# Row-expert schedule in run_experts: new row plan, finer interleaving of dots and row sums, coefficient transpose moved to mid-group

A Trainium2 kernel in raw Bass, reviewed for correctness before it was run.

## The reference

~~~python
import math
import jax, jax.numpy as jnp
from jax import lax
import numpy as np
D_MODEL = 1024
BATCH = 1
SEQ = 1024
DEPTH = 1
ROPE_THETA = 500000.0
NORM_EPS = 1e-6
NEG_INF = -1e30
BLK = 128
A_HEADS = 8
HEAD_DIM = 64
A_ROT_DIM = HEAD_DIM // 4
DIL_PATTERNS = ((128, 1), (512, 4), (2048, 16))
A_WIDTH = A_HEADS * HEAD_DIM
B_HEADS = 8
MLA_Q_RANK = 256
MLA_KV_RANK = 128
MLA_NOPE = 64
MLA_ROPE = 32
MLA_V = 64
B_WIDTH = B_HEADS * MLA_V
MIX_WIDTH = A_WIDTH + B_WIDTH
IN_SPLITS = (A_WIDTH, A_WIDTH, A_WIDTH, MLA_Q_RANK, MLA_KV_RANK, MLA_ROPE)
IN_WIDTH = sum(IN_SPLITS)
PEER_HEADS = 8
PEER_NKEYS = 128
PEER_EXPERTS = PEER_NKEYS * PEER_NKEYS
PEER_QDIM = 256
PEER_TOPK = 16
PEER_CHUNK = 128
kernel_name = "hybrid_dilated_mla_peer_layer"
def rmsnorm(x, g):
    xf = x.astype(jnp.float32)
    y = xf * lax.rsqrt(jnp.mean(xf * xf, axis=-1, keepdims=True) + NORM_EPS)
    return (y * g.astype(jnp.float32)).astype(x.dtype)
def rope(x, pos, rot_dim):
    half = rot_dim // 2
    inv = ROPE_THETA ** (-jnp.arange(half, dtype=jnp.float32) / half)
    ang = pos.astype(jnp.float32)[..., None] * inv
    cos = jnp.cos(ang)[:, :, None, :]
    sin = jnp.sin(ang)[:, :, None, :]
    xr = x[..., :rot_dim].astype(jnp.float32)
    x1, x2 = xr[..., :half], xr[..., half:]
    rot = jnp.concatenate([x1 * cos - x2 * sin, x2 * cos + x1 * sin], axis=-1).astype(x.dtype)
    return jnp.concatenate([rot, x[..., rot_dim:]], axis=-1)
def dilated_window_attention(q, k, v, window, dilation):
    b, s, h, e = q.shape
    span = window // dilation
    L = s // dilation
    nb = -(-L // BLK)
    Lp = nb * BLK
    def to_sub(t):
        t = t.reshape(b, L, dilation, h, e).transpose(0, 2, 1, 3, 4)
        return jnp.pad(t, ((0, 0), (0, 0), (0, Lp - L), (0, 0), (0, 0)))
    def band(t):
        t = jnp.pad(t, ((0, 0), (0, 0), (BLK, 0), (0, 0), (0, 0))).reshape(b, dilation, nb + 1, BLK, h, e)
        return jnp.concatenate([t[:, :, :-1], t[:, :, 1:]], axis=3)
    qb = to_sub(q).reshape(b, dilation, nb, BLK, h, e)
    kb = band(to_sub(k))
    vb = band(to_sub(v))
    scores = jnp.einsum('bdnqhe,bdnkhe->bdnhqk', qb, kb).astype(jnp.float32) * (e ** -0.5)
    qi = jnp.arange(BLK)[:, None]
    kj = jnp.arange(2 * BLK)[None, :]
    dist = qi + BLK - kj
    kpos = (jnp.arange(nb)[:, None, None] - 1) * BLK + kj[None]
    valid = (dist >= 0)[None] & (dist <= span)[None] & (kpos >= 0)
    scores = jnp.where(valid[None, None, :, None], scores, NEG_INF)
    m = jnp.max(scores, axis=-1, keepdims=True)
    p = jnp.exp(scores - m)
    den = jnp.sum(p, axis=-1)
    o = jnp.einsum('bdnhqk,bdnkhe->bdnqhe', p, vb.astype(jnp.float32))
    o = o / den.transpose(0, 1, 2, 4, 3)[..., None]
    lse = (m[..., 0] + jnp.log(den)).transpose(0, 1, 2, 4, 3)
    o = o.reshape(b, dilation, Lp, h, e)[:, :, :L].transpose(0, 2, 1, 3, 4).reshape(b, s, h, e)
    lse = lse.reshape(b, dilation, Lp, h)[:, :, :L].transpose(0, 2, 1, 3).reshape(b, s, h)
    return o, lse
def causal_attention_blocked(q, k, v):
    b, s, h, e = q.shape
    ev = v.shape[-1]
    nb = s // BLK
    scale = e ** -0.5
    qb = q.reshape(b, nb, BLK, h, e).transpose(1, 0, 2, 3, 4)
    kpos = jnp.arange(s)
    vf = v.astype(jnp.float32)
    def one_block(args):
        qblk, i = args
        sc = jnp.einsum('bqhe,bkhe->bhqk', qblk, k).astype(jnp.float32) * scale
        qpos = i * BLK + jnp.arange(BLK)
        sc = jnp.where(kpos[None, :] <= qpos[:, None], sc, NEG_INF)
        p = jax.nn.softmax(sc, axis=-1)
        return jnp.einsum('bhqk,bkhe->bqhe', p, vf)
    o = lax.map(one_block, (qb, jnp.arange(nb)))
    return o.transpose(1, 0, 2, 3, 4).reshape(b, s, h, ev)
def peer(hn, w_pq, sub_keys, u_emb, v_emb):
    b, s, d = hn.shape
    t = hn.reshape(b * s, d)
    q = (t @ w_pq).reshape(-1, PEER_HEADS, 2, PEER_QDIM // 2).astype(jnp.float32)
    sc = jnp.einsum('thpc,hpnc->thpn', q, sub_keys.astype(jnp.float32))
    vals, idx = lax.top_k(sc, PEER_TOPK)
    cand = vals[:, :, 0, :, None] + vals[:, :, 1, None, :]
    best, flat = lax.top_k(cand.reshape(cand.shape[0], PEER_HEADS, PEER_TOPK * PEER_TOPK), PEER_TOPK)
    i1 = jnp.take_along_axis(idx[:, :, 0], flat // PEER_TOPK, axis=-1)
    i2 = jnp.take_along_axis(idx[:, :, 1], flat % PEER_TOPK, axis=-1)
    expert = i1 * PEER_NKEYS + i2
    gate = jax.nn.softmax(best, axis=-1)
    nc = t.shape[0] // PEER_CHUNK
    def one_chunk(args):
        tc, ec, gc = args
        u_sel = u_emb[ec]
        act = jax.nn.gelu(jnp.einsum('td,thkd->thk', tc, u_sel).astype(jnp.float32), approximate=False)
        return jnp.einsum('thk,thkd->td', (act * gc).astype(tc.dtype), v_emb[ec])
    out = lax.map(one_chunk, (t.reshape(nc, PEER_CHUNK, d),
                              expert.reshape(nc, PEER_CHUNK, PEER_HEADS, PEER_TOPK),
                              gate.reshape(nc, PEER_CHUNK, PEER_HEADS, PEER_TOPK)))
    return out.reshape(b, s, d)
def setup_inputs(seed: int = 0) -> dict:
    key = jax.random.key(seed)
    ks = jax.random.split(key, 17)
    nrm = lambda k, shape, scale: jax.random.normal(k, shape, jnp.float32) * scale
    gain = lambda k, shape: 1.0 + 0.02 * jax.random.normal(k, shape, jnp.float32)
    x = jax.random.normal(ks[0], (BATCH, SEQ, D_MODEL), jnp.float32)
    offset = jax.random.randint(ks[1], (BATCH, 1), 0, 1024, dtype=jnp.int32)
    positions = (jnp.arange(SEQ, dtype=jnp.int32)[None, :] + offset).astype(jnp.int32)
    return {
        "x": x,
        "positions": positions,
        "g_mix": gain(ks[2], (DEPTH, D_MODEL)),
        "w_in": nrm(ks[3], (DEPTH, D_MODEL, IN_WIDTH), D_MODEL ** -0.5),
        "g_cq": gain(ks[4], (DEPTH, MLA_Q_RANK)),
        "w_uq": nrm(ks[5], (DEPTH, MLA_Q_RANK, B_HEADS * (MLA_NOPE + MLA_ROPE)), MLA_Q_RANK ** -0.5),
        "g_ckv": gain(ks[6], (DEPTH, MLA_KV_RANK)),
        "w_ukv": nrm(ks[7], (DEPTH, MLA_KV_RANK, B_HEADS * (MLA_NOPE + MLA_V)), MLA_KV_RANK ** -0.5),
        "w_out": nrm(ks[8], (DEPTH, MIX_WIDTH, D_MODEL), MIX_WIDTH ** -0.5),
        "g_ffn": gain(ks[9], (DEPTH, D_MODEL)),
        "w_pq": nrm(ks[10], (DEPTH, D_MODEL, PEER_HEADS * PEER_QDIM), D_MODEL ** -0.5),
        "sub_keys": nrm(ks[11], (DEPTH, PEER_HEADS, 2, PEER_NKEYS, PEER_QDIM // 2), (PEER_QDIM // 2) ** -0.5),
        "u_emb": nrm(ks[12], (DEPTH, PEER_EXPERTS, D_MODEL), D_MODEL ** -0.5),
        "v_emb": nrm(ks[13], (DEPTH, PEER_EXPERTS, D_MODEL), PEER_HEADS ** -0.5),
        "g_final": gain(ks[14], (D_MODEL,)),
    }
def reference(x, positions, g_mix, w_in, g_cq, w_uq, g_ckv, w_ukv, w_out, g_ffn,
              w_pq, sub_keys, u_emb, v_emb, g_final):
    b, s, _ = x.shape
    offs = np.cumsum(IN_SPLITS)[:-1].tolist()
    h = x
    for l in range(DEPTH):
        hn = rmsnorm(h, g_mix[l])
        proj = hn @ w_in[l]
        qa, ka, va, cq, ckv, kr = jnp.split(proj, offs, axis=-1)
        qa = rope(qa.reshape(b, s, A_HEADS, HEAD_DIM), positions, A_ROT_DIM)
        ka = rope(ka.reshape(b, s, A_HEADS, HEAD_DIM), positions, A_ROT_DIM)
        va = va.reshape(b, s, A_HEADS, HEAD_DIM)
        outs, lses = [], []
        for window, dilation in DIL_PATTERNS:
            o_i, lse_i = dilated_window_attention(qa, ka, va, window, dilation)
            outs.append(o_i)
            lses.append(lse_i)
        wts = jax.nn.softmax(jnp.stack(lses, axis=0), axis=0)
        o_a = jnp.einsum('pbsh,pbshe->bshe', wts, jnp.stack(outs, axis=0)).astype(h.dtype)
        qm = (rmsnorm(cq, g_cq[l]) @ w_uq[l]).reshape(b, s, B_HEADS, MLA_NOPE + MLA_ROPE)
        q_m = jnp.concatenate([qm[..., :MLA_NOPE], rope(qm[..., MLA_NOPE:], positions, MLA_ROPE)], axis=-1)
        kv = (rmsnorm(ckv, g_ckv[l]) @ w_ukv[l]).reshape(b, s, B_HEADS, MLA_NOPE + MLA_V)
        k_rope = rope(kr[:, :, None, :], positions, MLA_ROPE)
        k_m = jnp.concatenate([kv[..., :MLA_NOPE],
                               jnp.broadcast_to(k_rope, (b, s, B_HEADS, MLA_ROPE))], axis=-1)
        o_m = causal_attention_blocked(q_m, k_m, kv[..., MLA_NOPE:]).astype(h.dtype)
        mixed = jnp.concatenate([o_a.reshape(b, s, A_WIDTH), o_m.reshape(b, s, B_WIDTH)], axis=-1)
        h = h + mixed @ w_out[l]
        h = h + peer(rmsnorm(h, g_ffn[l]), w_pq[l], sub_keys[l], u_emb[l], v_emb[l])
    return rmsnorm(h, g_final)
_drawn_inputs = setup_inputs
def setup_inputs(seed=0):
    import zlib
    import numpy as np
    out = dict(_drawn_inputs(seed))
    spreads = {}
    factors = {'g_mix': 4.135, 'g_cq': 7.603, 'g_ckv': 4.954, 'g_final': 8.261, 'g_ffn': 8.0}
    for name, (base, spread) in spreads.items():
        noise = np.random.default_rng([zlib.crc32(name.encode()), seed]).standard_normal(out[name].shape)
        drawn = base * np.exp(spread * noise) if base else spread * noise
        out[name] = __import__('jax').numpy.asarray(drawn.astype(out[name].dtype))
    for name, factor in factors.items():
        out[name] = (out[name] * factor).astype(out[name].dtype)
    return out
~~~

## The kernel before

This version passed the check below.

Parts that the change does not touch are left out, as marked.

~~~python
from contextlib import ExitStack
import concourse.bass as bass
from concourse import mybir
P = 128
SEQ = 1024
D = 1024
NT = SEQ // P
KD = D // P
BANK = 512
HA, EA, ROT_A = 8, 64, 16
HM, NOPE, ROPE, VM = 8, 64, 32, 64
EM = NOPE + ROPE
QR, KR = 256, 128
WA = HA * EA
IN_W = 3 * WA + QR + KR + ROPE
UQ_W = HM * EM
UKV_W = HM * (NOPE + VM)
C_AT = 3 * WA
KV_AT = C_AT + QR
KR_AT = KV_AT + KR
MQ, MK, MV = 0, HM * EM, 2 * HM * EM
SM_W = 2 * HM * EM + HM * VM
NF = ROPE // 2
EPS = 1e-6
PH, NKEY, PQ, TOPK = 8, 128, 256, 16
HALFQ = PQ // 2
RUN = [TOPK // (a + 1) for a in range(TOPK)]
RUN_AT = [sum(RUN[:a]) for a in range(TOPK)]
NC_ = sum(RUN)
NEXP = NKEY * NKEY
UNITS, UNIT, PIECES = 7, 64, 4
T0 = UNITS * UNIT
TD = SEQ - T0
GT = (T0 + P - 1) // P
FT = T0 // P
NDT = NT - FT
HALF_AT = T0 % P
CH = 2
PRE = 16
PRE_STEP, PRE_AT = 8, 3
ACT_BANKS = (TD + BANK - 1) // BANK
ACT_COLS = TD // ACT_BANKS
TWO_PI_HI = 6.28125
TWO_PI_LO = 1.9353071795864769e-3
ROUND = 12582912.0
BIG = 1e30
ONE = 1
LOWEST = -3.0e38
f32 = mybir.dt.float32
f32r = mybir.dt.float32r
# ... lines 51 to 53 left out
ALU = mybir.AluOpType
ACT = mybir.ActivationFunctionType
AX = mybir.AxisListType.X
# ... lines 57 to 85 left out
class Core:
    def __init__(self, nc, ctx, ins, out):
        self.nc, self.i, self.out = nc, ins, out
        self.sb = lambda name, shape, dt=f32, c=ctx: c.enter_context(nc.sbuf_tensor(name, shape, dt))
        self.ps = ctx.enter_context(nc.psum_tensor("psum", [P, 8, BANK], f32))
# ... lines 91 to 93 left out
        self.act_own, self.dve_own = (ctx.enter_context(nc.semaphore(n)) for n in ("act_own", "dve_own"))
        dram = lambda name, shape: nc.dram_tensor(name, shape, f32, kind="Internal").ap()
# ... lines 96 to 103 left out
    def scope(self, ctx):
        sb = lambda name, shape, dt=f32: ctx.enter_context(self.nc.sbuf_tensor(name, shape, dt))
        sem = lambda name: ctx.enter_context(self.nc.semaphore(name))
# ... lines 107 to 109 left out
def project_in(core, heads_a, heads_m, mask, mask_in):
    nc, ps, res = core.nc, core.ps, core.res
    I = core.i
    with ExitStack() as ctx:
# ... lines 114 to 122 left out
        ang = sb("ang", [P, NT, NF])
        turn = sb("turn", [P, NT, NF])
        trig = sb("trig", [P, 2, NT, NF])
        ss = sb("ss", [P, 2])
# ... lines 127 to 149 left out
        SLOTS = 4
        PER = 16
        def width(c):
            return min(BANK, IN_W - c * BANK)
        x_v = I["x"].rearrange("b (i p) d -> p (b i) d", p=P)
        w_v = I["w_in"].rearrange("l (k p) n -> p (l k) n", p=P)
        LAST = NT // 2 - 1
# ... lines 157 to 196 left out
        def _(act):
            own = Own(act, core.act_own)
            with nc.allow_non_contiguous_dma(reason="gains and positions as columns"):
                act.dma_start(g_mix[:, :], column(I["g_mix"][0], KD)).then_inc(mix_in, 16)
                act.dma_start(pos_i[:, :], I["positions"].rearrange("b (i p) -> p (b i)", p=P)).then_inc(small_in, 16)
# ... lines 202 to 438 left out
def attend(core, mixT, mask, nat_a, nat_m, w_out, w_out_in):
    nc, ps = core.nc, core.ps
    PAIRS_A, PAIRS = HA // 2, (HA + HM) // 2
    STEPS = PAIRS * NT
    UNITS = 2 * STEPS
    OUT_BANK = 6
    with ExitStack() as ctx:
# ... lines 446 to 536 left out
        def _(pe):
            def turn_head(p, n):
                k, z, half = pieces(p)[n]
                N = pieces_before(p) + n
# ... lines 541 to 550 left out
            def scores(s):
                p, i = s // NT, s % NT
                nk = (i + 1) * P
                if i == 0:
                    pe.wait_ge(head_copied, pieces_before(p) + len(pieces(p)) // 2)
                if i == NT // 2:
                    pe.wait_ge(head_copied, pieces_before(p + 1))
# ... lines 558 to 562 left out
                for c in range(0, nk, BANK):
                    w = min(BANK, nk - c)
                    for k in range(2):
# ... lines 566 to 568 left out
                        if c + w == nk:
                            last.then_inc(score_done, 1)
            def turn(s, k, f):
                b, nb = fills(s)[f]
                if f == 0:
# ... lines 574 to 690 left out
def project_out(core, mix, w_out, w_out_in, hn_hi, hn_lo, w_raw, keys, pq_in):
    nc, ps, res = core.nc, core.ps, core.res
    with ExitStack() as ctx:
# ... lines 694 to 713 left out
        LAST = NT // 2 - 1
# ... lines 715 to 723 left out
        def _(sp):
# ... lines 725 to 734 left out
            for k in range(2):
                sp.wait_ge(row_sent[k], 16 * len(range(k, GT, 2)))
            sp.wait_ge(h_sent, 16 * NT)
            sp.wait_ge(pq_in, 32)
        @block.tensor
        def _(pe):
# ... lines 741 to 748 left out
            def turn_hidden(n, k):
# ... lines 750 to 754 left out
                last.then_inc(hnT_done, 1)
            def pair(n, first, last):
                multiply(n, 0)
                if not first:
# ... lines 759 to 765 left out
        def _(act):
# ... lines 767 to 775 left out
            def copy_hi(n, k):
                act.wait_ge(full_ready, ONE + n * 2 + k + 1)
                act.sem_inc(held, 1)
                nc.scalar.activation(hn_hi[:, :, slice((n * 2 + k) * P, (n * 2 + k + 1) * P)], full[:, k, :, :], ACT.Copy
                                     ).then_inc(hi_ready, 1)
            def pair(n, first, last):
                norms(n, 0)
                if not first:
# ... lines 784 to 790 left out
        def _(dve):
# ... lines 792 to 812 left out
            def low(n, k):
                dve.wait_ge(hi_ready, ONE + n * 2 + k + 1)
                at = slice((n * 2 + k) * P, (n * 2 + k + 1) * P)
                nc.vector.tensor_tensor(hn_lo[:, :, at], full[:, k, :, :], hn_hi[:, :, at].bitcast(f32), ALU.subtract
                                        ).then_inc(lo_ready, 1)
            def pair(n, first, last):
                add(n, 0)
                if not first:
# ... lines 821 to 833 left out
def route(core, hn_hi, hn_lo, w_raw, keys, slotT, eid, eidT, sgate):
    nc, ps = core.nc, core.ps
    NS = PH * TOPK
    QT = 4
    NQ = NT // QT
    HALF = TOPK // 2
    NEAR = [HALF // (a + 1) for a in range(HALF)]
    NEAR_AT = [sum(NEAR[:a]) for a in range(HALF)]
    NN = sum(NEAR)
    with ExitStack() as ctx:
# ... lines 844 to 1148 left out
        def _(dve):
# ... lines 1150 to 1177 left out
            def look(h, q):
                if not isinstance(h, int) or h * NQ + q >= 2:
                    dve.wait_ge(found_ready, ONE + h * NQ + q - 1)
                for z in range(2):
                    c = (NN, NC_)[z]
                    nc.vector.tensor_tensor(
# ... lines 1184 to 1187 left out
                        ALU.is_equal).then_inc(hit_ready, 1)
            def total(h, q):
                dve.wait_ge(found_ready, ONE + h * NQ + q + 1)
                near_f, far = (founds[z][:, :, :, :] for z in range(2))
# ... lines 1192 to 1215 left out
            def finish_keys(h):
# ... lines 1217 to 1224 left out
                for z in range(2):
                    own.mark(nc.vector.tensor_copy(slot[:, z, :, bass.ds(h * TOPK, TOPK)], key_i[:, z, :, :]))
            def head(h, b, first=False, split_next=True):
                for z in range(2):
                    dve.wait_ge(sc_out, ONE + h * 2 + z + 1)
# ... lines 1230 to 1236 left out
                    if not first:
                        (finish_gates, finish_keys)[z](h - 1)
                if not first:
                    dve.wait_ge(number_ready, ONE + h)
                own.mark(nc.vector.tensor_scalar(top_key[:, 0, :, :], top_u[:, 0, :, :], float(NKEY), None, ALU.mult))
# ... lines 1242 to 1253 left out
                own.restart()
            head(0, 0, first=True)
            with dve.Fori(0, NH2 - 1) as it:
                head(it * 2 + 1, 1)
# ... lines 1258 to 1263 left out
class Lead:
    def __init__(self, core, ctx):
        nc = core.nc
        self.hn_in, self.u_hi_ready, self.u_lo_ready = (ctx.enter_context(nc.semaphore(x)) for x in (
            "hn_in", "u_hi_ready_e", "u_lo_ready_e"))
        self.u_in, self.v_in, self.last_sent = ([ctx.enter_context(nc.semaphore(f"{x}{c}")) for c in range(2)]
                                                for x in ("u_in", "v_in", "last_sent"))
        sb = lambda name, shape, dt=f32: ctx.enter_context(nc.sbuf_tensor(name, shape, dt, side="right"))
# ... lines 1272 to 1285 left out
def spread_gates(core, slotT, outer):
    nc, ps = core.nc, core.ps
    OCT = 8
    TU = BANK // NKEY
    NB = OCT // TU
    BUFS = 2
    PS_BUFS = 4
    EDGES = [0, *range(P - HALF_AT, TD + 1, P)]
    NOCT = TD // OCT
    ON_ACT = 6
    LEAD = 8
    with ExitStack() as ctx:
        sb, new_sem = core.scope(ctx)
        made = []
        def sem(name):
            made.append(new_sem(name))
            return made[-1]
        with nc.sbuf_tensor("gates1", [P, NKEY, P], f32, side="right") as gates1:
            pass
        lead = Lead(core, outer)
        gates = [ctx.enter_context(nc.sbuf_tensor("gates0", [P, NKEY, P], f32, side="right")), gates1]
        one2 = sb("one2", [P, BUFS, NKEY, OCT], bf16)
        first = sb("first", [P, BUFS, OCT, NKEY])
        second = sb("second", [P, BUFS, OCT, NKEY])
        iota_f = core.iota
# ... lines 1311 to 1324 left out
        def _(sp):
            dst = core.scr_g.rearrange("j i t -> i j t")
            for tile in range(NDT - 1):
                a, b = EDGES[tile], EDGES[tile + 1]
                sp.wait_ge(gates_out, b // OCT)
                sp.dma_start(dst[:, :, a:b], gates[tile % 2][:, :, 0:b - a]).then_inc(sent[tile % 2], 16)
            assert NDT % 2 == 1
            sp.wait_ge(sent[1], 16 * (NDT // 2))
            sp.dma_start(lead.u_raw[:, 0, :], core.i["uT"][0]).then_inc(lead.u_in[0], 16)
# ... lines 1334 to 1343 left out
        def _(dve):
# ... lines 1345 to 1349 left out
            for n in range(NOCT):
# ... lines 1351 to 1358 left out
                for t in range(OCT):
                    at = n * OCT + t
                    nc.vector.tensor_scalar(first[:, b, t, :], iota_f[:, :], flat[:, 0, at:at + 1], flat[:, 2, at:at + 1],
                                            ALU.is_equal, ALU.mult).then_inc(first_ready, 1)
                dve.wait_ge(ones_ready, n + 1)
# ... lines 1364 to 1368 left out
        def _(pe):
            for n in range(NOCT):
# ... lines 1371 to 1375 left out
                for t in range(OCT):
                    slot = ps[:, bank + t // TU, :].rearrange("p (i t) -> p t i", t=TU)[:, t % TU, :]
                    last = nc.tensor.matmul(slot, first[:, b, t, :], second[:, b, t, :], start=True, stop=True)
                last.then_inc(spread_done, 1)
        @block.scalar
# ... lines 1381 to 1390 left out
                if at == 0:
                    need(act, sent[tile % 2], 16 * (tile // 2))
                act.wait_ge(spread_done, n + 1)
                nc.scalar.activation(
                    gates[tile % 2][:, :, at:at + OCT].rearrange("p j (u t) -> p j u t", u=NB),
                    ps[:, bank:bank + NB, :].rearrange("p u (j t) -> p j u t", t=TU), ACT.Copy).then_inc(gates_out, 1)
            widen(0)
            for n in range(NOCT):
                if n + 1 < NOCT:
                    widen(n + 1)
                else:
                    for c in range(CH):
                        lead.copy_u(nc, act, c)
                copy_out(n)
            act.wait_ge(gates_out, NOCT)
            act.dma_start(core.scr_g.rearrange("j i t -> i j t")[:, LEAD:, EDGES[-2]:], gates[0][:, LEAD:, :]
                          ).then_inc(lead.last_sent[1], 16)
    return lead
def plan(first, rate, most):
    total = UNITS * UNIT
    turn, wrote = [], []
    u_by, v_by = [0] * first, [0] * first
    while v_by[-1] < total:
        g, u, v = len(u_by), u_by[-1], v_by[-1]
        if len(turn) < UNITS and u >= (len(turn) + 1) * UNIT and len(wrote) >= PIECES * len(turn):
            turn.append(g)
        ready = sum(UNIT for t in turn if t < g) - v
        nv = min(ready, rate if u == total else rate // 8 * 4 + 4)
        nu = min(total - u, most, rate - nv)
        while len(wrote) * (UNIT // PIECES) < v + nv:
            wrote.append(g)
        u_by.append(u + nu)
        v_by.append(v + nv)
    return u_by, v_by, turn, wrote
def run_experts(core, eid, eidT, sgate, lead):
    nc, ps = core.nc, core.ps
    NG = NKEY // CH
    FILLS = KD
    ACTS, COLS = ACT_BANKS, ACT_COLS
    OUT_AT, OUT_PAIRS = 2, 2
    SUM_AT = 6
    NS = UNITS * UNIT
    STRIPS = 4
    ROWS = UNIT // STRIPS
    WIDE = P // STRIPS
    PIECE = ROWS // PIECES
    STRIP = (STRIPS * PIECE + 1) * WIDE
    U_RING, V_RING = 4, 8
    u_by, v_by, TURN, WROTE = plan(1, 15, 12)
    assert len(u_by) <= NG
    while len(u_by) < NG:
        u_by.append(NS)
        v_by.append(NS)
    CLOSE = [next(g for g in range(NG) if v_by[g] >= (x + 1) * UNIT) + 1 for x in range(UNITS)]
    early_units = [x for x in range(UNITS) if CLOSE[x] + 2 < NG]
    late_units = [x for x in range(UNITS) if x not in early_units]
    assert len(late_units) <= 1
    in_loop = [x for x in range(UNITS) if x == 0 or CLOSE[x - 1] + 3 < NG]
    TILES = [(P - HALF_AT, 0), *((P, P - HALF_AT + i * P) for i in range(NDT - 1))]
    with ExitStack() as ctx:
        sb, new_sem = core.scope(ctx)
        made = []
        def sem(name):
            made.append(new_sem(name))
            return made[-1]
        late = lambda name, shape, dt=f32: ctx.enter_context(nc.sbuf_tensor(name, shape, dt, side="right"))
        hn_hi, hn_lo, u_raw, u_hi, u_lo, v_raw = (lead.hn_hi, lead.hn_lo, lead.u_raw, lead.u_hi, lead.u_lo,
                                                  lead.v_raw)
        hn_in, u_in, v_in, last_sent = lead.hn_in, lead.u_in, lead.v_in, lead.last_sent
        u_hi_ready, u_lo_ready = lead.u_hi_ready, lead.u_lo_ready
        w = sb("w", [P, CH, TD])
# ... lines 1462 to 1468 left out
        junk = late("junk_e", [P, D], bf16)
        dots, coef, coefT = late("dots", [P, 2, UNIT]), late("coef", [P, 2, P]), late("coefT", [P, UNIT])
        strip = late("strip", [P, 2, STRIP])
        tail_in, tail_zero, early_in, gain_in, unit_sent, y_sent, rest_in = (sem(x) for x in (
# ... lines 1473 to 1481 left out
        out_done, added, dot_ready, row_gelu, coef_ready = (sem(x) for x in (
            "out_done", "added", "dot_ready", "row_gelu", "coef_ready"))
        coef_turned, coefT_ready, strip_zero, strip_ready, sums_done, sums_added = (sem(x) for x in (
            "coef_turned", "coefT_ready", "strip_zero", "strip_ready", "sums_done", "sums_added"))
        acc_turned, rest_added = sem("acc_turned"), sem("rest_added")
        clear_counts(nc, made)
# ... lines 1488 to 1492 left out
        def place(n):
            return n // PRE_STEP if n % PRE_STEP == PRE_AT and n // PRE_STEP < PRE else None
        def reals(n):
            return sum(place(m) is None for m in range(n))
        def before(n):
            n -= CH
            while n >= 0 and place(n) is not None:
                n -= CH
            return n
        def turns(g):
            return [x for x in range(UNITS) if g == TURN[x]]
        def closes(g):
            return [x for x in early_units if g == CLOSE[x]]
# ... lines 1506 to 1508 left out
        def _(sp):
            out_v = core.out.rearrange("b (i p) d -> p (b i) d", p=P)
            def load_u(g, c):
                n = g * CH + c
                if g < NG and place(n) is None:
                    if before(n) >= 0:
                        sp.wait_ge(u_hi_ready, reals(before(n)) + 1)
                        sp.wait_ge(u_lo_ready, reals(before(n)) + 1)
                    sp.dma_start(u_raw[:, c, :], core.i["uT"][n]).then_inc(u_in[c], 16)
            def load_gate(g, c):
                if g < NG:
                    need(sp, w_hi_ready, (g - 1) * CH + c + 1)
                    need(sp, w_lo_ready, (g - 1) * CH + c + 1)
                    sp.dma_start(w[:, c, :], core.scr_g[g * CH + c]).then_inc(gate_in[c], 16)
            def load_early(g, c):
                k = place(g * CH + c)
                if g < NG and k is not None:
                    need(sp, w_ready, (k - 1) * PRE_STEP + PRE_AT + 1 if k else 0)
                    sp.dma_start(early[:, :], core.scr_act[k]).then_inc(early_in, 16)
            def load_v(g, c):
                if g < NG:
                    need(sp, v_hi_ready, (g - 1) * CH + c + 1)
                    need(sp, v_lo_ready, (g - 1) * CH + c + 1)
                    sp.dma_start(v_raw[:, c, :], v_v[g * CH + c]).then_inc(v_in[c], 16)
            def load_rows(x):
                if x < UNITS:
                    need(sp, dot_ready, (x - 1) * UNIT)
                    src = core.scr_rows[x % 2 * UNIT:(x % 2 + 1) * UNIT, x // 2, :]
                    for h in range(2):
                        sp.dma_start(rows[h * UNIT:(h + 1) * UNIT, x % 2, :], src).then_inc(rows_in[x % 2], 16)
            def load_tail(x):
                if x < UNITS:
                    sp.wait_ge(tail_zero, 1)
                    need(sp, unit_sent, 16 * STRIPS * x)
                    for k in range(STRIPS):
                        at = x % 2 * UNIT + k * ROWS
                        sp.dma_start(tail[k * WIDE:k * WIDE + ROWS, :], core.scr_h[at:at + ROWS, x // 2, :]
                                     ).then_inc(tail_in, 16)
            def store_unit(x):
                sp.wait_ge(y_ready, x + 1)
                for k in range(STRIPS):
                    at = x % 2 * UNIT + k * ROWS
                    sp.dma_start(out_v[at:at + ROWS, x // 2, :], tail[k * WIDE:k * WIDE + ROWS, :]
                                 ).then_inc(unit_sent, 16)
# ... lines 1553 to 1570 left out
            sp.dma_start(gain[:, :], core.i["g_final"].rearrange("(o d) -> o d", o=1).to_broadcast([P, D])
                         ).then_inc(gain_in, 16)
            for g in range(NG):
                load_v(g + 1, 0)
                load_v(g + 1, 1)
# ... lines 1576 to 1580 left out
                load_u(g + 3, 1)
                for x in turns(g):
                    load_rows(x + 2)
                for x in closes(g - 3):
                    load_tail(x + 1)
                for x in closes(g - 2):
                    store_unit(x)
            sp.wait_ge(dot_ready, NS)
            for x, (n, at) in enumerate(TILES):
                sp.dma_start(rest(x)[0:n, :], core.scr_h[P - n:, FT + x, :]).then_inc(rest_in, 16)
# ... lines 1591 to 1599 left out
        def _(pool):
# ... lines 1601 to 1604 left out
            def gather_u(n):
                x, k = n // UNIT, n % UNIT
                need(pool, dot_ready, n - U_RING + 1)
                pool.indirect_dma_start(u_ring[:, n % U_RING, :], None, core.i["u_rows"],
                                        bass.IndirectOffsetOnAxis(eid[:, x // 2, x % 2, k:k + 1], 0)
                                        ).then_inc(u_row_in[n % U_RING], 16)
            def gather_v(m):
                x, t = m // UNIT, m % UNIT % STRIPS * ROWS + m % UNIT // STRIPS
                need(pool, sums_done, (m - V_RING) // STRIPS + 1)
                col = x % 2 * UNIT + t
                pool.indirect_dma_start(v_ring[:, m % V_RING, :], None, core.i["v_rows"],
                                        bass.IndirectOffsetOnAxis(eidT[:, x // 2, col:col + 1], 0)
                                        ).then_inc(v_row_in[m % V_RING], 16)
            u = v = 0
            for g in range(1, NG):
                nu, nv = u_by[g] - u_by[g - 1], v_by[g] - v_by[g - 1]
                for e in range(nu + nv):
                    if (u - u_by[g - 1]) * (nu + nv) <= e * nu and u < u_by[g]:
                        gather_u(u)
                        u += 1
# ... lines 1625 to 1628 left out
        def _(pe):
            def activations(g, c):
                n = g * CH + c
                if g >= NG or place(n) is not None:
                    return
                pe.wait_ge(u_hi_ready, reals(n) + 1)
# ... lines 1635 to 1637 left out
                for a in range(ACTS):
                    for m, (x, y, j) in enumerate(terms):
                        last = nc.tensor.matmul(ps[:, a, 0:COLS], x[:, c, j, :], y[:, j, a * COLS:(a + 1) * COLS],
                                                start=m == 0, stop=m == len(terms) - 1)
                last.then_inc(act_done, 1)
            def out(g, fills):
                b = g % 2
                pe.wait_ge(w_hi_ready, (g + 1) * CH)
                pe.wait_ge(w_lo_ready, (g + 1) * CH)
                pe.wait_ge(v_hi_ready, (g + 1) * CH)
                pe.wait_ge(v_lo_ready, (g + 1) * CH)
                for f in fills:
                    F = g * FILLS + f
                    need(pe, added, F - OUT_PAIRS + 1)
                    terms = [(x, y, c) for c in range(CH) for x, y in ((v_hi, w_hi), (v_hi, w_lo), (v_lo, w_hi))]
                    for m, (x, y, c) in enumerate(terms):
                        for a in range(ACTS):
                            last = nc.tensor.matmul(ps[:, OUT_AT + F % OUT_PAIRS * 2 + a, 0:COLS],
                                                    x[:, c, f * P:(f + 1) * P], y[:, b, c, a * COLS:(a + 1) * COLS],
                                                    start=m == 0, stop=m == len(terms) - 1)
                    last.then_inc(out_done, 1)
            def turn_coef(g, x):
                F = g * FILLS
                need(pe, added, F - OUT_PAIRS + 1)
                pe.wait_ge(coef_ready, x + 1)
                nc.tensor.transpose(ps[:, OUT_AT + F % OUT_PAIRS * 2, 0:P], coef[:, x % 2, :], core.ident[:, :]
                                    ).then_inc(coef_turned, 1)
                pe.wait_ge(coefT_ready, x + 1)
            def sums(q):
                x, i = q // ROWS, q % ROWS
                p = q // PIECE
                if i == 0:
                    need(pe, sums_added, x)
                if q % PIECE == 0:
                    pe.wait_ge(strip_ready, p + 1)
                for k in range(STRIPS):
                    n = q * STRIPS + k
                    pe.wait_ge(v_row_in[n % V_RING], 16 * (n // V_RING + 1))
                for half in range(2):
                    for k in range(STRIPS):
                        n = q * STRIPS + k
                        at = (k * PIECE + i % PIECE) * WIDE + WIDE - 1 - i
                        last = nc.tensor.matmul(ps[k * WIDE:(k + 1) * WIDE, SUM_AT + half, :],
                                                strip[:, p % 2, at:at + WIDE],
                                                v_ring[:, n % V_RING, half * BANK:(half + 1) * BANK],
                                                start=i == 0, stop=i == ROWS - 1)
                last.then_inc(sums_done, 1)
            nexts = [0]
            def catch_up(rows_by):
                while (nexts[0] + 1) * STRIPS <= rows_by:
                    sums(nexts[0])
                    nexts[0] += 1
            def turn_acc(x):
                n, at = TILES[x]
                if x == 0:
                    pe.wait_ge(added, NG * FILLS)
                need(pe, rest_added, x - 2)
                for j in range(KD):
                    last = nc.tensor.transpose(ps[0:n, x % 3 * 2 + j // 4, j % 4 * P:(j % 4 + 1) * P],
                                               acc[:, j, at:at + n], core.ident[:, :])
                last.then_inc(acc_turned, 1)
            pe.wait_ge(hn_in, 32)
            activations(0, 0)
            activations(0, 1)
            for g in range(NG):
                activations(g + 1, 0)
                catch_up(v_by[g - 1] if g else 0)
                for x in turns(g):
                    turn_coef(g, x)
                out(g, range(FILLS // 2))
                activations(g + 1, 1)
                catch_up((v_by[g - 1] + v_by[g]) // 2 if g else 0)
                out(g, range(FILLS // 2, FILLS))
            catch_up(NS)
            for x in range(NDT):
                turn_acc(x)
        def order(x, dense):
            return UNITS + x if dense else x
        @block.scalar
        def _(act):
            def copy_u(g, c):
                n = g * CH + c
                if g < NG and place(n) is None:
                    act.wait_ge(u_in[c], 16 * sum(place(m) is None for m in range(c, n + 1, CH)))
                    if before(n) >= 0:
                        act.wait_ge(act_done, reals(before(n)) + 1)
                    nc.scalar.activation(u_hi[:, c, :, :], u_raw[:, c, :].rearrange("p (j e) -> p j e", e=P),
                                         ACT.Copy).then_inc(u_hi_ready, 1)
            def gelu(g, c):
                if g < NG and place(g * CH + c) is None:
                    act.wait_ge(act_done, reals(g * CH + c) + 1)
                    nc.scalar.activation(ps[:, 0:ACTS, 0:COLS], ps[:, 0:ACTS, 0:COLS], ACT.Gelu).then_inc(gelu_ready, 1)
            def copy_w(g, c):
                if g < NG:
                    act.wait_ge(w_ready, g * CH + c + 1)
                    need(act, out_done, (g - 1) * FILLS)
                    nc.scalar.activation(w_hi[:, g % 2, c, :], w[:, c, :], ACT.Copy).then_inc(w_hi_ready, 1)
            def copy_v(g, c):
                act.wait_ge(v_in[c], 16 * (g + 1))
                need(act, out_done, g * FILLS)
                nc.scalar.activation(v_hi[:, c, :], v_raw[:, c, :], ACT.Copy).then_inc(v_hi_ready, 1)
            def unit_gelu(x):
                act.wait_ge(dot_ready, (x + 1) * UNIT)
                nc.scalar.activation(dots[:, x % 2, :], dots[:, x % 2, :], ACT.Gelu).then_inc(row_gelu, 1)
            def chunk(g, c):
# ... lines 1743 to 1761 left out
            chunk(0, 1)
            for g in range(NG):
                for x in turns(g):
                    unit_gelu(x)
                copy_v(g, 0)
# ... lines 1767 to 1780 left out
        def _(dve):
            own = Own(dve, core.dve_own)
            def split_u(g, c):
                if g < NG and place(g * CH + c) is None:
                    dve.wait_ge(u_hi_ready, reals(g * CH + c) + 1)
                    nc.vector.tensor_tensor(u_lo[:, c, :, :], u_raw[:, c, :].rearrange("p (j e) -> p j e", e=P),
                                            u_hi[:, c, :, :].bitcast(f32), ALU.subtract).then_inc(u_lo_ready, 1)
            def gated(g, c):
                if g < NG:
                    dve.wait_ge(gate_in[c], 16 * (g + 1))
                    if place(g * CH + c) is not None:
# ... lines 1792 to 1797 left out
            def split_w(g, c):
                if g < NG:
                    dve.wait_ge(w_hi_ready, g * CH + c + 1)
                    nc.vector.tensor_tensor(w_lo[:, g % 2, c, :], w[:, c, :], w_hi[:, g % 2, c, :].bitcast(f32),
# ... lines 1802 to 1806 left out
            def add(g, f):
                if g < 0:
                    return
                F = g * FILLS + f
                dve.wait_ge(out_done, F + 1)
                at = OUT_AT + F % OUT_PAIRS * 2
                into = acc[:, f, :].rearrange("p (a t) -> p a t", a=ACTS)
                if g == 0:
                    nc.vector.tensor_copy(into, ps[:, at:at + 2, 0:COLS]).then_inc(added, 1)
                else:
                    need(dve, added, F - FILLS + 1)
                    nc.vector.tensor_tensor(into, ps[:, at:at + 2, 0:COLS], into, ALU.add).then_inc(added, 1)
            def dot(n):
                x, k = n // UNIT, n % UNIT
                if k == 0:
                    dve.wait_ge(rows_in[x % 2], 32 * (x // 2 + 1))
                dve.wait_ge(u_row_in[n % U_RING], 16 * (n // U_RING + 1))
                u = u_ring[:, n % U_RING, :]
                nc.vector.tensor_tensor_reduce(out=u, in0=u, in1=rows[:, x % 2, :], scale=1.0, scalar=0.0,
                                               op0=ALU.mult, op1=ALU.add, accum_out=dots[:, x % 2, k:k + 1]
                                               ).then_inc(dot_ready, 1)
            def some_dots(g, a, b):
                if g:
                    n = u_by[g] - u_by[g - 1]
                    for d in range(n * a // 14, n * b // 14):
                        dot(u_by[g - 1] + d)
            def coefficients(x):
                dve.wait_ge(row_gelu, x + 1)
                need(dve, coef_turned, x - 1)
                twice = lambda t: t.rearrange("p (o k) -> p o k", o=1).to_broadcast([P, 2, UNIT])
                nc.vector.tensor_tensor(coef[:, x % 2, :].rearrange("p (h k) -> p h k", h=2), twice(dots[:, x % 2, :]),
                                        twice(sgate[:, x // 2, x % 2, :]), ALU.mult).then_inc(coef_ready, 1)
            def take_coef(g, x):
                at = OUT_AT + g * FILLS % OUT_PAIRS * 2
                dve.wait_ge(coef_turned, x + 1)
                need(dve, strip_ready, x * PIECES)
                for h in range(2):
                    half = slice(h * UNIT, (h + 1) * UNIT)
                    own.mark(nc.vector.tensor_copy(coefT[half, :], ps[half, at, half]))
                own.sync()
                dve.sem_inc(coefT_ready, 1)
            def write_strip(g):
                for p in range(UNITS * PIECES):
                    if WROTE[p] == g:
                        b = p % PIECES
                        if p == 0:
                            dve.wait_ge(strip_zero, 1)
                        dve.wait_ge(coefT_ready, p // PIECES + 1)
                        need(dve, sums_done, (p - 1) * PIECE)
                        nc.vector.tensor_copy(
                            strip[:, p % 2, WIDE - 1:STRIP - 1:WIDE].rearrange("p (q r) -> p q r", q=STRIPS),
                            coefT[:, :].rearrange("p (q m) -> p q m", q=STRIPS)[:, :, b * PIECE:(b + 1) * PIECE]
# ... lines 1859 to 1874 left out
                n = TILES[x][0] if dense else P
                dve.wait_ge(ss_ready, o + 1)
                nc.vector.tensor_scalar(norm_ss[0:n, o:o + 1], norm_ss[0:n, o:o + 1], 1.0 / D, EPS, ALU.mult, ALU.add
                                        ).then_inc(ms_ready, 1)
            def scale(x, dense):
                o = order(x, dense)
                n = TILES[x][0] if dense else P
                y = rest(x)[0:n, :] if dense else tail[:, :]
                dve.wait_ge(rms_ready, o + 1)
                own.link(nc.vector.reciprocal(norm_r[0:n, o:o + 1], norm_r[0:n, o:o + 1]))
                nc.vector.scalar_tensor_tensor(out=y, in0=y, scalar=norm_r[0:n, o:o + 1], in1=gain[0:n, :],
                                               op0=ALU.mult, op1=ALU.mult).then_inc(y_ready, 1)
            gated(0, 0)
            split_u(1, 0)
            split_w(0, 0)
            gated(0, 1)
            split_u(1, 1)
            split_w(0, 1)
            H = FILLS // 2
            for g in range(NG):
                add(g - 1, FILLS - 1)
                write_strip(g)
                some_dots(g, 0, 2)
                split_v(g, 0)
                split_v(g, 1)
                for x in turns(g):
                    coefficients(x)
                some_dots(g, 2, 6)
                gated(g + 1, 0)
                split_u(g + 2, 0)
                split_w(g + 1, 0)
                for x in closes(g):
                    close(x)
                for x in turns(g):
                    take_coef(g, x)
                for f in range(H):
                    add(g, f)
                some_dots(g, 6, 14)
                gated(g + 1, 1)
                split_u(g + 2, 1)
                split_w(g + 1, 1)
                for x in closes(g - 1):
                    mean(x, False)
                for f in range(H, FILLS - 1):
                    add(g, f)
                for x in closes(g - 2):
                    if x == 0:
                        dve.wait_ge(gain_in, 16)
                    scale(x, False)
            add(NG - 1, FILLS - 1)
            for x in late_units:
                close(x)
            for x in range(NDT):
                add_rest(x)
                if x:
                    mean(x - 1, True)
                    scale(x - 1, True)
                else:
                    for y in late_units:
                        mean(y, False)
                        scale(y, False)
            mean(NDT - 1, True)
            scale(NDT - 1, True)
def layer(nc, ins, out):
    with ExitStack() as ctx, ExitStack() as outer:
        core = Core(nc, ctx, ins, out)
        with ExitStack() as mid:
# ... lines 1942 to 1944 left out
            right = lambda name, shape: att.enter_context(nc.sbuf_tensor(name, shape, f32, side="right"))
# ... lines 1946 to 1956 left out
            hn_hi, hn_lo = (hidden.enter_context(nc.sbuf_tensor(n, [P, KD, SEQ], f32r, side="right"))
                            for n in ("hn_hi", "hn_lo"))
            w_raw = hidden.enter_context(nc.sbuf_tensor("w_raw", [P, KD, PQ], f32, side="right"))
            keys = hidden.enter_context(nc.sbuf_tensor("keys", [P, 2, 2, HALFQ], f32, side="right"))
            pq_in = outer.enter_context(nc.semaphore("pq_in"))
            clear_counts(nc, (pq_in,))
            project_out(core, mix, w_out, w_out_in, hn_hi, hn_lo, w_raw, keys, pq_in)
        with ExitStack() as peer:
            eid = peer.enter_context(nc.sbuf_tensor("eid", [P, GT, 2, UNIT], i32))
            eidT = peer.enter_context(nc.sbuf_tensor("eidT", [P, GT, P], i32))
            sgate = peer.enter_context(nc.sbuf_tensor("sgate", [P, GT, 2, UNIT], f32))
            slots = peer.enter_context(ExitStack())
            slotT = slots.enter_context(nc.sbuf_tensor("slotT", [P, 3, TD], f32))
# ... lines 1970 to 1974 left out
NAMES = ["x", "positions", "g_mix", "w_in", "g_cq", "w_uq", "g_ckv", "w_ukv", "w_out", "g_ffn",
# ... lines 1976 to 2000 left out
def kernel(**inputs):
# ... lines 2002 to 2008 left out
    ins = {n.removeprefix("in_"): nc.dram_tensor(n, a.shape, mybir.dt.from_np(a.dtype), kind="ExternalInput").ap()
           for n, a in arrays.items()}
    out = nc.dram_tensor("out", (1, SEQ, D), f32, kind="ExternalOutput").ap()
# ... lines 2012 to 2015 left out
~~~

## The change

The change evens out the work of the token rows that are handled by gathered expert rows while the dense experts run over the 64 groups. `plan` now budgets 16 gathered rows per group with at most 9 dots, never lets one group's value rows cross a unit boundary, and speeds up once all dots are done. The vector engine spreads dots one or two at a time between its splits and adds, and the tensor engine takes row sums in quarters of a group. The coefficient transpose moves between the two halves of `out`, so the tensor engine can run sums and activations before it has to wait for `coefT_ready`.

~~~diff
--- before.py
+++ after.py
@@ -28,8 +28,9 @@
 RUN_AT = [sum(RUN[:a]) for a in range(TOPK)]
 NC_ = sum(RUN)
 NEXP = NKEY * NKEY
 UNITS, UNIT, PIECES = 7, 64, 4
+ROWS_A_GROUP, MOST_DOTS, LAST_ROWS = 16, 9, 16
 T0 = UNITS * UNIT
 TD = SEQ - T0
 GT = (T0 + P - 1) // P
 FT = T0 // P
@@ -1405,24 +1406,26 @@
             act.wait_ge(gates_out, NOCT)
             act.dma_start(core.scr_g.rearrange("j i t -> i j t")[:, LEAD:, EDGES[-2]:], gates[0][:, LEAD:, :]
                           ).then_inc(lead.last_sent[1], 16)
     return lead
-def plan(first, rate, most):
+def plan(groups):
     total = UNITS * UNIT
     turn, wrote = [], []
-    u_by, v_by = [0] * first, [0] * first
+    u_by, v_by = [0], [0]
     while v_by[-1] < total:
         g, u, v = len(u_by), u_by[-1], v_by[-1]
         if len(turn) < UNITS and u >= (len(turn) + 1) * UNIT and len(wrote) >= PIECES * len(turn):
             turn.append(g)
-        ready = sum(UNIT for t in turn if t < g) - v
-        nv = min(ready, rate if u == total else rate // 8 * 4 + 4)
-        nu = min(total - u, most, rate - nv)
+        ready = min(sum(UNIT for t in turn if t < g) - v, UNIT - v % UNIT)
+        nv = min(ready, LAST_ROWS if u == total and v % UNIT else 8)
+        nu = min(total - u, ROWS_A_GROUP - nv, MOST_DOTS)
         while len(wrote) * (UNIT // PIECES) < v + nv:
             wrote.append(g)
         u_by.append(u + nu)
         v_by.append(v + nv)
-    return u_by, v_by, turn, wrote
+    spare = groups - len(u_by)
+    assert spare >= 0
+    return u_by + [total] * spare, v_by + [total] * spare, turn, wrote
 def run_experts(core, eid, eidT, sgate, lead):
     nc, ps = core.nc, core.ps
     NG = NKEY // CH
     FILLS = KD
@@ -1435,13 +1438,9 @@
     WIDE = P // STRIPS
     PIECE = ROWS // PIECES
     STRIP = (STRIPS * PIECE + 1) * WIDE
     U_RING, V_RING = 4, 8
-    u_by, v_by, TURN, WROTE = plan(1, 15, 12)
-    assert len(u_by) <= NG
-    while len(u_by) < NG:
-        u_by.append(NS)
-        v_by.append(NS)
+    u_by, v_by, TURN, WROTE = plan(NG)
     CLOSE = [next(g for g in range(NG) if v_by[g] >= (x + 1) * UNIT) + 1 for x in range(UNITS)]
     early_units = [x for x in range(UNITS) if CLOSE[x] + 2 < NG]
     late_units = [x for x in range(UNITS) if x not in early_units]
     assert len(late_units) <= 1
@@ -1656,14 +1655,13 @@
                                                     x[:, c, f * P:(f + 1) * P], y[:, b, c, a * COLS:(a + 1) * COLS],
                                                     start=m == 0, stop=m == len(terms) - 1)
                     last.then_inc(out_done, 1)
             def turn_coef(g, x):
-                F = g * FILLS
+                F = g * FILLS + FILLS // 2
                 need(pe, added, F - OUT_PAIRS + 1)
                 pe.wait_ge(coef_ready, x + 1)
                 nc.tensor.transpose(ps[:, OUT_AT + F % OUT_PAIRS * 2, 0:P], coef[:, x % 2, :], core.ident[:, :]
                                     ).then_inc(coef_turned, 1)
-                pe.wait_ge(coefT_ready, x + 1)
             def sums(q):
                 x, i = q // ROWS, q % ROWS
                 p = q // PIECE
                 if i == 0:
@@ -1699,16 +1697,21 @@
             pe.wait_ge(hn_in, 32)
             activations(0, 0)
             activations(0, 1)
             for g in range(NG):
+                old, new = (v_by[g - 1], v_by[g] - v_by[g - 1]) if g else (0, 0)
                 activations(g + 1, 0)
-                catch_up(v_by[g - 1] if g else 0)
+                catch_up(old)
+                out(g, range(FILLS // 2))
                 for x in turns(g):
                     turn_coef(g, x)
-                out(g, range(FILLS // 2))
+                catch_up(old + new // 4)
                 activations(g + 1, 1)
-                catch_up((v_by[g - 1] + v_by[g]) // 2 if g else 0)
+                catch_up(old + new // 2)
+                for x in turns(g):
+                    pe.wait_ge(coefT_ready, x + 1)
                 out(g, range(FILLS // 2, FILLS))
+                catch_up(old + new * 3 // 4)
             catch_up(NS)
             for x in range(NDT):
                 turn_acc(x)
         def order(x, dense):
@@ -1827,18 +1830,18 @@
                                                ).then_inc(dot_ready, 1)
             def some_dots(g, a, b):
                 if g:
                     n = u_by[g] - u_by[g - 1]
-                    for d in range(n * a // 14, n * b // 14):
+                    for d in range(n * a // 9, n * b // 9):
                         dot(u_by[g - 1] + d)
             def coefficients(x):
                 dve.wait_ge(row_gelu, x + 1)
                 need(dve, coef_turned, x - 1)
                 twice = lambda t: t.rearrange("p (o k) -> p o k", o=1).to_broadcast([P, 2, UNIT])
                 nc.vector.tensor_tensor(coef[:, x % 2, :].rearrange("p (h k) -> p h k", h=2), twice(dots[:, x % 2, :]),
                                         twice(sgate[:, x // 2, x % 2, :]), ALU.mult).then_inc(coef_ready, 1)
             def take_coef(g, x):
-                at = OUT_AT + g * FILLS % OUT_PAIRS * 2
+                at = OUT_AT + (g * FILLS + FILLS // 2) % OUT_PAIRS * 2
                 dve.wait_ge(coef_turned, x + 1)
                 need(dve, strip_ready, x * PIECES)
                 for h in range(2):
                     half = slice(h * UNIT, (h + 1) * UNIT)
@@ -1889,35 +1892,42 @@
             split_w(0, 0)
             gated(0, 1)
             split_u(1, 1)
             split_w(0, 1)
-            H = FILLS // 2
             for g in range(NG):
                 add(g - 1, FILLS - 1)
                 write_strip(g)
-                some_dots(g, 0, 2)
+                some_dots(g, 0, 1)
                 split_v(g, 0)
+                some_dots(g, 1, 2)
                 split_v(g, 1)
                 for x in turns(g):
                     coefficients(x)
-                some_dots(g, 2, 6)
+                some_dots(g, 2, 3)
                 gated(g + 1, 0)
                 split_u(g + 2, 0)
                 split_w(g + 1, 0)
                 for x in closes(g):
                     close(x)
+                add(g, 0)
+                some_dots(g, 3, 4)
+                add(g, 1)
+                add(g, 2)
+                some_dots(g, 4, 5)
+                add(g, 3)
                 for x in turns(g):
                     take_coef(g, x)
-                for f in range(H):
-                    add(g, f)
-                some_dots(g, 6, 14)
+                some_dots(g, 5, 7)
                 gated(g + 1, 1)
                 split_u(g + 2, 1)
                 split_w(g + 1, 1)
                 for x in closes(g - 1):
                     mean(x, False)
-                for f in range(H, FILLS - 1):
-                    add(g, f)
+                add(g, 4)
+                some_dots(g, 7, 8)
+                add(g, 5)
+                add(g, 6)
+                some_dots(g, 8, 9)
                 for x in closes(g - 2):
                     if x == 0:
                         dve.wait_ge(gain_in, 16)
                     scale(x, False)
~~~

## The check

The check is the build for the chip, then a run in the instruction-level simulator with its race detector on. The run must end, and the outputs must be finite and agree with the reference within bounds. The ways it can end:

A. it passes
B. a data race: two accesses to the same memory (SBUF, PSUM or DRAM) that nothing orders, a PSUM bank conflict among them
C. a semaphore race: a wait that different increments can meet, or an increment or clear that is not ordered with a wait and can change what the wait sees
D. deadlock or hang: instructions wait on each other for ever, whether the build finds the cycle, the simulator stops, or the run times out
E. NaN or inf turns up in an output or on the way
F. wrong values: finite, but they differ from the reference by more than the check allows
G. a read of memory that was never written or still holds another tile's data, or an access out of bounds
H. the build refuses the kernel: no space, an operand or instruction that the hardware rules do not allow, or a check of the builder such as low-precision accumulation
I. the chip stops the program with an error

## The review, before the run

**The plan, run by hand.**
- Groups 1 to 9 give 9 dots each, so `u_by[9]` is 81. After that nu = nv = 8.
- TURN = 9, 17, 25, 33, 41, 49, 57.
- WROTE = 10, 12, 14, 16, then every second group up to 56, then 58, 59, 60, 61.
- `u` reaches 448 in group 55.
- `v` runs 368, 384 (g=56), 384, 392, 408, 424, 440, 448 (g=62).
- The lists have 63 entries, so `spare` is 1 and the assert holds.
- CLOSE = 18, 26, 34, 42, 50, 57, 63. Only unit 6 is late, and `load_tail(6)` falls in group 60, so it is inside the loop.

**Bank of the coefficient transpose (least trusted).**
- F is now `g * FILLS + FILLS // 2`, and F % 2 = 0, so the transpose lands in bank 2. `take_coef` computes the same bank.
- Bank 2 was last written by `out(g, 2)`. `need(pe, added, F - OUT_PAIRS + 1)` waits for 8g+3, which is `add(g, 2)`.
- `out(g, 4)` is the next writer. `pe.wait_ge(coefT_ready, x + 1)` now stands directly before it, and `take_coef` signals only after `own.sync()`.
- Between them the tensor engine touches only banks 0, 1, 6 and 7. The Trainium skill's PSUM page forbids two engines on one bank and quadrant at once, and this order respects that.

**Cycle around a turn.**
- PE needs `coef_ready` (DVE, before the adds) and `add(g, 2)`.
- DVE runs adds 0 to 3 and then waits for `coef_turned`. `out(g, 3)` precedes the transpose on PE, so `add(g, 3)` can finish.
- Before waiting for `coefT_ready`, PE runs `activations(g + 1, 1)`. Its act banks are freed by `gated(g + 1, 0)`, which DVE runs before `take_coef`.
- `unit_gelu` needs dots only through `u_by[g-1]`, which DVE finishes in the previous group.

**Gathers, dots and sums.**
- Every `old` is a multiple of 8. With 8 and 8, Pool alternates u and v.
- The first mid-group sum, `catch_up(old + 4)`, needs v rows 0 to 3. These stand behind u0 to u3, and u3 needs only dots of earlier groups.
- The last v row needs sums through `old`, which `catch_up(old)` provides at the start of the group.
- With 16 rows no u gathers remain. Row old+8 needs one more sum, and `catch_up(old + new // 4)` does it.
- Ring reuse is still tied to `dot_ready` and `sums_done`, with one semaphore per slot.

**Strips and coefT.**
- Each group writes at most one piece. `write_strip` needs (p-1)·4 sums. Among the tightest are p=26 at g=60 (100 needed, 102 from rows 408) and p=27 at g=61 (104 against 106).
- Every piece used in group g is written in a group ≤ g, at the start of DVE's group.
- `take_coef(x)` needs 4x pieces. The plan's `len(wrote)` test ensures they were written in earlier groups.

**Unit closing.**
- `v` stops at each multiple of 64, so `catch_up(old)` completes the unit before `out(g, 0)`.
- The next unit's first sum waits on `sums_added`. DVE's `close` comes before `add(g, 0)`, while PE reaches that sum after `out(g, 3)`.
- Tail steps fall at CLOSE+1, +2 and +3. The smallest gap between closes is 6.

**Counts.**
- `some_dots` cuts 0, 1, 2, 3, 4, 5, 7, 8, 9 over 9 are contiguous, so each group runs exactly n dots.
- `add` keeps the order 7 (previous group), then 0 to 6.
- The final `catch_up(NS)` remains.

**Buffers.**
- `dots[:, x % 2]` for unit 2 starts in group 15, after `coefficients(0)` in group 9. Later units repeat the spacing.
- Rows for unit 2 are requested at TURN[0] = 9.

**Numerics and build.** Row order within each sum is unchanged, so arithmetic is the same. No tile size, dtype or access pattern changes, and the visible uses of the removed `H` are all gone.

What remains open is the omitted ACT and `close` code. It is unchanged, and close and turn shared groups under the old plan too (24, 41, 50).

A 88%, B 3%, C 1%, D 5%, E 0.5%, F 1%, G 0.5%, H 0.7%, I 0.3%.

Forecast: A.

## The result

The version passed the check. It also gave the right result on a Trainium2 chip.

## An earlier try

An earlier version of this change deadlocked:

~~~text
DeadlockException: Deadlock detected!
simulate(): machine quiescent with 9 timeline(s) still parked — deadlock:
  core 0 I-11744: parked on SemWait { wait: SyncWait { sync_type: semaphore, id: 133, ant_name: Some("w_hi_ready"), wait_mode: sem_ge_imm, wait_value: Some(57), wait_reg: None }, receive_overhead_ns: 0 }
  core 0 I-13853: parked on SemWait { wait: SyncWait { sync_type: semaphore, id: 120, ant_name: Some("sums_done"), wait_mode: sem_ge_imm, wait_value: Some(33), wait_reg: None }, receive_overhead_ns: 8 }
  core 0 I-21954: parked on SemWait { wait: SyncWait { sync_type: semaphore, id: 119, ant_name: Some("sums_added"), wait_mode: sem_ge_imm, wait_value: Some(2), wait_reg: None }, receive_overhead_ns: 12 }
  core 0 I-30940: parked on SemWait { wait: SyncWait { sync_type: semaphore, id: 136, ant_name: Some("act_done"), wait_mode: sem_ge_imm, wait_value: Some(50), wait_reg: None }, receive_overhead_ns: 8 }
  core 0 I-30942: parked on DeviceAcquire { device: Engine { engine: Activation, component: WAIT_STAGE }, role: OTHER, parts: DeviceParts { mask: 65535, mode: 0 } }
[cut]
~~~

From that version to this one:

~~~diff
--- before.py
+++ after.py
@@ -23,19 +23,19 @@
 NF = ROPE // 2
 EPS = 1e-6
 PH, NKEY, PQ, TOPK = 8, 128, 256, 16
 HALFQ = PQ // 2
 RUN = [TOPK // (a + 1) for a in range(TOPK)]
 RUN_AT = [sum(RUN[:a]) for a in range(TOPK)]
 NC_ = sum(RUN)
 NEXP = NKEY * NKEY
 UNITS, UNIT, PIECES = 7, 64, 4
-ROWS_A_GROUP, MOST_DOTS, LAST_ROWS = 15, 10, 16
+ROWS_A_GROUP, MOST_DOTS, LAST_ROWS = 16, 9, 16
 T0 = UNITS * UNIT
 TD = SEQ - T0
 GT = (T0 + P - 1) // P
 FT = T0 // P
 NDT = NT - FT
 HALF_AT = T0 % P
 CH = 2
 PRE = 16
 PRE_STEP, PRE_AT = 8, 3
@@ -1409,21 +1409,21 @@
     return lead
 def plan(groups):
     total = UNITS * UNIT
     turn, wrote = [], []
     u_by, v_by = [0], [0]
     while v_by[-1] < total:
         g, u, v = len(u_by), u_by[-1], v_by[-1]
         if len(turn) < UNITS and u >= (len(turn) + 1) * UNIT and len(wrote) >= PIECES * len(turn):
             turn.append(g)
-        ready = sum(UNIT for t in turn if t < g) - v
-        nu = min(total - u, 7 + g % 2 if ready else MOST_DOTS)
-        nv = min(ready, ROWS_A_GROUP - nu if nu else LAST_ROWS)
+        ready = min(sum(UNIT for t in turn if t < g) - v, UNIT - v % UNIT)
+        nv = min(ready, LAST_ROWS if u == total and v % UNIT else 8)
+        nu = min(total - u, ROWS_A_GROUP - nv, MOST_DOTS)
         while len(wrote) * (UNIT // PIECES) < v + nv:
             wrote.append(g)
         u_by.append(u + nu)
         v_by.append(v + nv)
     spare = groups - len(u_by)
     assert spare >= 0
     return u_by + [total] * spare, v_by + [total] * spare, turn, wrote
 def run_experts(core, eid, eidT, sgate, lead):
     nc, ps = core.nc, core.ps
~~~

## Which parts matter

Each of these was run through the same check:

- the change without its part at lines 1660 to 1665 (from `F = g * FILLS`) of the kernel before: failed with a data race ("PsumBankConflict: PSUM bank conflict (core 0): PE WRITE(psum) and the earlier DVE READ(psum) both use PSUM bank 2, partitions 0-31, and nothing orders them: the earlier instruction is DVE instruction #3073 and engine PE is only synchronized with DVE instructions through #3072. Two engines may not access one 2048-byte PSUM bank within the same 32-partition quadrant at the same time, reads included and whether or not their bytes overlap (here partitions 0-127 on DVE and 0-127 on PE): the bank is one single-ported RAM per partition and the hardware does not")
- the change without its part at lines 1703 to 1840 (from `activations(g + 1, 0)`) of the kernel before: deadlocked ("DeadlockException: Deadlock detected! / simulate(): machine quiescent with 8 timeline(s) still parked — deadlock: /   core 0 I-11281: parked on SemWait { wait: SyncWait { sync_type: semaphore, id: 130, ant_name: Some("v_lo_ready"), wait_mode: sem_ge_imm, wait_value: Some(6), wait_reg: None }, receive_overhead_ns: 0 }")

## Why

**Unit boundary: what the earlier try decides.** The earlier try differed only in `plan` and its constants.
- Run by hand, its plan gives `v_by[25]` = 127 and `v_by[26]` = 135, so group 26 crosses row 128. Unit 1 then has `CLOSE[1]` = 27.
- At the end of PE's group 26, `catch_up(old + new * 3 // 4)` reaches 133. That issues `sums(32)`, the first sum of unit 2, which runs `need(pe, sums_added, x)` with x = 2.
- Later in PE order, in group 27, stands `activations(28, 0)`.
- On DVE, `gated(28, 0)` stands in group 27 before `close(1)`. The body of `close` is left out; by its place in the cycle it supplies `sums_added`.
- So PE waits at `sums(32)` for `close(1)`. DVE cannot pass `gated(28, 0)` until ACT's `gelu(28, 0)` is done (that wait is in lines left out, so it is inferred), and `gelu(28, 0)` waits for `activations(28, 0)` behind PE's own wait.

The printed values agree.
- `sums_added` 2 is x = 2.
- `act_done` 50 is `reals(56) + 1`, since seven chunks below 56 are precomputed.
- `sums_done` 33 is `gather_v(136)`.
- `w_hi_ready` 57 fits `load_gate(29, 0)`.

The DVE's own wait is in the part cut off.

The final plan caps `ready` with `UNIT - v % UNIT`. A unit now ends with its group, for example `v_by[17]` = 64 and `CLOSE[0]` = 18. In group 18 PE issues `activations(19, 0)`, then `catch_up(64)`. The next unit's first sum comes only at `catch_up(old + new // 2)`, after `out(18, 3)` and `activations(19, 1)`. DVE can therefore reach `close(0)` without anything PE issues after that sum.

**Bank 2 at the turn.** The transpose now follows `out(g, 2)`, which fills bank 2. With `F = g * FILLS + FILLS // 2`, the wait is for 8g+3 adds, which includes `add(g, 2)`, the last reader of bank 2.

The run without this part kept `F = g * FILLS`, whose wait is only 8g-1. The strongest add wait PE then had came from `out(g, 3)`, 8g+2, which stops at `add(g, 1)`. The tool reported a conflict on bank 2 between a PE write and a DVE read one instruction past PE's last synchronisation. That fits `add(g, 1)` and `add(g, 2)`, which are neighbours in the code. The bank index is 2 under either formula; what F changes is the wait. That run also kept the `coefT_ready` wait directly after the transpose, which is too late to order the transpose's write. The Trainium skill's PSUM page says the chip does not arbitrate such accesses.

The next writer of bank 2 is `out(g, 4)`, held by `pe.wait_ge(coefT_ready, x + 1)` just before the second half.

**Dots against gathers.** The calls to `some_dots` now end at 9 and the divisor is 9, so all n dots run. The run without the part at lines 1703 to 1840 kept 14. Group 1 then ran 9·9//14 = 5 of its 9 dots.
- Pool's `gather_u(9)` needs `dot_ready` 6.
- DVE in group 2 reaches `dot(9)` in `some_dots(2, 1, 2)`, which stands after `split_v(2, 0)` and before `split_v(2, 1)`. It waits for that gather.

Each waits for the other. A parked wait on `v_lo_ready` 6 is exactly the increment of `split_v(2, 1)`.

**What is not settled.** That run also kept PE's old loop order, but it stopped in group 2, before the first turn, so it does not test that order. By reading, the old order with the new F would block PE at group 9, waiting for `add(9, 2)` before issuing `out(9, 2)`; not run. Moving the `coefT_ready` wait was not tried alone. Nor was the unit cap alone with the earlier constants (not run).

## On a chip

The simulator's race detector found nothing, and the version also gave the right result on a Trainium2 chip, so the pass held there; this rests on the stated result. The skill's PSUM page says that two engines using one bank and quadrant at the same time give an error status on the chip, and that colliding reads mostly return wrong data. How fast the new schedule is on a chip is not shown.

## The review in hindsight

The forecast of A was right, and three of its steps are the ones the runs bear out.

- The bank bullet worked out that `need(pe, added, F - OUT_PAIRS + 1)` waits for 8g+3, "which is `add(g, 2)`". The run without the new F failed with a bank 2 conflict that fits that access.
- The counts bullet checked that the cuts "over 9 are contiguous, so each group runs exactly n dots". The run without the new divisor, which also lacked PE's new order, deadlocked before any turn.
- The unit bullet said "`v` stops at each multiple of 64" and placed `close` before `add(g, 0)`, with PE's next-unit sum after `out(g, 3)`. The earlier try lacked that stop and deadlocked there.

One link was left implicit. To reach `close`, DVE must first pass `gated(g + 1, 0)`, which needs `activations(g + 1, 0)` from PE. The review named `gated(g + 1, 0)` only under the coefficient turn, as what frees the act banks, and did not state this need, though it is what closed the cycle in the earlier try. The visible PE and DVE loops show where both calls stand, and the review's answer still holds.

Its hand-run plan and the 57 and 63 closes also check out.

## What to carry to other kernels

When a static schedule is retuned, run the plan by hand and look for the group in which a unit boundary falls; then check that the engine waiting there has already issued everything the releasing engine needs first. When a PSUM write is moved later in a loop, recompute its wait from the last access to that bank by another engine at the new place, because the bank number can stay the same while the old wait becomes too weak. When loop work is cut into fractions, check that the last cut equals the divisor, or a ring that counts completions can stall.
